# A change to a kernel

A Trainium2 kernel in raw Bass. Each change is traced through the code before it is run; then its result is given, and at the end why.

## The inputs

From the reference program:

~~~python
D_MODEL = 1024
BATCH = 1
SEQ = 1024
DEPTH = 1
N_META = 16
GRID_W = 64
BRANCH_W = D_MODEL // 2
D_MIX = 3 * BRANCH_W
NORM_EPS = 1e-6
NA_HD = 64
NA_HEADS = BRANCH_W // NA_HD
WIN_R = 8
WIN_C = 16
GLA_HEADS = 4
GLA_DV = BRANCH_W // GLA_HEADS
GLA_DK = GLA_DV // 2
GLA_KW = GLA_HEADS * GLA_DK
GLA_LR = 16
GLA_NORMALIZER = 16.0
GLA_CHUNK = 64
GLA_NORM_EPS = 1e-5
RW_N = 64
RW_HEADS = BRANCH_W // RW_N
RW_W_LORA = 64
RW_A_LORA = 64
RW_V_LORA = 32
RW_GN_EPS = 64e-5
CONV_W = 3
NA_COLS = 4 * BRANCH_W
GLA_COLS = 2 * GLA_KW + 2 * BRANCH_W + 2 * GLA_LR
RW_SHIFT_COLS = 3 * BRANCH_W + 2 * RW_W_LORA + 2 * RW_A_LORA
RW_COLS = RW_SHIFT_COLS + BRANCH_W
P_IN = NA_COLS + GLA_COLS + RW_COLS
_first_inputs = first_inputs
_narrow_inputs = first_inputs
DEPTH_2 = 2
N_MIXERS = 2
HEAD_DIM = 64
N_Q_HEADS = D_MODEL // HEAD_DIM
N_KV_HEADS = N_Q_HEADS // 4
GQA_GROUP = N_Q_HEADS // N_KV_HEADS
WINDOW = 128
BLOCK = 128
ROT_DIM = HEAD_DIM // 4
ROPE_THETA = 500000.0
def setup_inputs(seed=0):
    out = dict(first_inputs(seed))
    for name, value in second_inputs(seed + 1).items():
        if name != "x":
            out[name + "_2"] = value
    return out
def setup_inputs(seed=0):
    import zlib
    import numpy as np
    out = dict(_drawn_inputs(seed))
    spreads = {}
    factors = {'attn_sink_2': 64.0, 'lru_b_rgate_2': 55.421, 'lru_b_igate_2': 33.595}
    for name, (base, spread) in spreads.items():
        noise = np.random.default_rng([zlib.crc32(name.encode()), seed]).standard_normal(out[name].shape)
        drawn = base * np.exp(spread * noise) if base else spread * noise
        out[name] = __import__('jax').numpy.asarray(drawn.astype(out[name].dtype))
    for name, factor in factors.items():
        out[name] = (out[name] * factor).astype(out[name].dtype)
    return out
~~~

## The kernel

This version passes the check below. Parts that the changes do not touch are left out, as marked.

~~~python
from contextlib import ExitStack, contextmanager
import numpy as np
import concourse.bass as bass
from concourse import mybir
F32 = mybir.dt.float32
I32 = mybir.dt.int32
U32 = mybir.dt.uint32
ALU = mybir.AluOpType
ACT = mybir.ActivationFunctionType
AX = mybir.AxisListType
P = 128
D = 1024
KD = D // P
SEQ = 1024
META = 16
CH = 64
X0 = CH
M0 = X0 - META
COLS = X0 + SEQ
NT = SEQ // P
NC = SEQ // CH
SPANS = [(M0, 5 * CH + META), (6 * CH, 6 * CH), (12 * CH, 5 * CH)]
SEQ_SPANS = [(X0, 512), (X0 + 512, 512)]
HALVES = [(0, 512), (512, 512)]
BW = 512
NA_COLS, GLA_COLS = 4 * BW, 3 * BW + 32
RW0 = NA_COLS + GLA_COLS
HALF = (slice(0, 64), slice(64, 128))
WIN_R, WIN_C = 8, 16
RPB_R, RPB_C = 2 * WIN_R - 1, 2 * WIN_C - 1
RPB_PAD = CH
NEG = -1e30
RB = 4
DECAY = float(np.exp(-0.5))
ALPHA = 4 ** 0.25
LN_EPS = 1e-5
NE, FF, CAP = 16, 1024, 128
# ... lines 38 to 42 left out
        self.sem, self.n = sem, 0
    def up(self, by=1):
        self.n += by
        return self.sem, by
    def now(self):
        return self.sem, self.n
# ... lines 49 to 59 left out
    def sb(self, name, shape, dt=F32):
        return self.own(name, shape, dt)
    def sem(self, name):
        t = Tally(self.ctx.enter_context(self.nc.semaphore(f"{name}_{self.number}")))
        self.tallies.append(t)
        return t
# ... lines 66 to 68 left out
        for first in [n for n in numbers if n - 1 not in numbers]:
# ... lines 70 to 79 left out
        st = Stage(k, sb, ctx)
# ... lines 81 to 83 left out
    gp, done = k.nc.gpsimd, k.constants_done
# ... lines 85 to 92 left out
        gp.affine_select(out=ap, in_=ap, compare_op=ALU.is_ge, fill=0.0, base=base, pattern=[[col, cols]],
                         channel_multiplier=part).then_inc(*done.up())
# ... lines 95 to 116 left out
        g_in, zeroed = st.sem("norm_g_in"), st.sem("hnT_zeroed")
        squared, meaned, rooted, inverted = st.sem("squared"), st.sem("meaned"), st.sem("rooted"), st.sem("inverted")
        scaled, turned, stored = st.sem("scaled"), st.sem("turned"), st.sem("hnT_stored")
        n = NT + 1
        rows = [P] * NT + [META]
        col = [slice(X0 + t * P, X0 + (t + 1) * P) for t in range(NT)] + [slice(M0, X0)]
        src = [io["x"][0, t * P:(t + 1) * P, :] for t in range(NT)] + [io["meta"]]
        def sync(sp):
            sp.dma_start(gcol[:, :], io["norm_g_cols"]).then_inc(*g_in.up(16))
            for i in range(n):
                if i >= 4:
                    sp.wait_ge(turned.sem, i - 3)
                sp.dma_start(xt[i % 4][0:rows[i], :], src[i]).then_inc(*x_in[i % 4].up(16))
        def gpsimd(gp):
            gp.memset(hnT[:, :, 0:M0], 0.0).then_inc(*zeroed.up())
# ... lines 132 to 181 left out
def project(pe, ps, w, src, spans, banks, out_rows=P):
    for j, (col, n) in enumerate(spans):
        for d in range(KD):
            m = pe.matmul(ps[banks + j][0:out_rows, 0:n], w[:, d, 0:out_rows], src[:, d, col:col + n], start=d == 0,
                          stop=d == KD - 1)
        yield m
# ... lines 188 to 190 left out
def loop(st, n):
    st.restart()
    with st.nc.Fori(0, n) as i:
        yield i
        st.restart()
def attention_branch(k, c, ps, io, hnT, mix, sb):
    nc = k.nc
    with stage(k, sb) as st:
        NP, NR = BW // P, SEQ // CH
        wb = [st.sb(f"w_block{i}", [P, KD, P]) for i in range(4)]
        qT, kT, vT = st.sb("na_q", [P, COLS]), st.sb("na_k", [P, COLS]), st.sb("na_v", [P, COLS])
        gate = st.sb("na_gate", [P, SEQ])
        vt, vm = st.sb("na_v_tiles", [P, NC, P]), st.sb("na_v_meta", [META, P])
        bias = st.sb("na_bias", [P, NP * RPB_R, CH])
# ... lines 205 to 208 left out
        w3 = w_blocks(io["w_in"][0])
        g = st.sem("na_setup")
        bias_in = st.sem("na_bias_in")
        w_in = [st.sem(f"na_w_in{i}") for i in range(4)]
        projected, copied, sig, gated = st.sem("projected"), st.sem("qkv_copied"), st.sem("gate_sigmoid"), st.sem("gated")
# ... lines 214 to 216 left out
        pv, oscaled, oturned, outed = st.sem("pv"), st.sem("o_scaled"), st.sem("o_turned"), st.sem("outed")
        mix_out = st.sem("mix_out")
# ... lines 219 to 253 left out
        def sync(sp, p):
            for j in range(4):
                sp.dma_start(wb[j][:, :, :], w3[:, :, bass.ds(p * P + j * BW, P)]).then_inc(*w_in[j].up(16))
            sp.wait_ge(outed.sem, 2 * NR)
            sp.dma_start(mix[p], oT[:, :]).then_inc(*mix_out.up(16))
            sp.wait_ge(mix_out.sem, 16)
# ... lines 260 to 391 left out
    for d, at in ((0, 0), (1, CH - 1)):
# ... lines 393 to 397 left out
    back = slice(COLS - 1, X0 - 1, -1)
# ... lines 399 to 410 left out
        wb = [st.sb(f"w_block{i}", [P, KD, P]) for i in range(4)]
# ... lines 412 to 414 left out
        up, upb, upp = st.sb("gla_up", [16, 2, 2 * P]), st.sb("gla_up_bias", [P, 2, 2]), st.sb("gla_up_pair", [16, 2, P])
        ng = st.sb("gla_norm", [P, 1])
        gate, o = st.sb("gla_gate", [P, 2, SEQ]), st.sb("gla_out", [P, 2, SEQ])
        lw, cum, tmp, qe, ke = ([st.sb(f"gla_{n}{d}", [P, COLS]) for d in range(2)]
                                for n in ("log_decay", "sums", "tmp", "qe", "ke"))
        dec = [st.sb(f"gla_dec{d}", [P, NC + 1]) for d in range(2)]
        q2, k2, vc, kt, vt, at, ds = ([st.sb(f"gla_{n}{d}", [P, RB, P]) for d in range(2)]
                                      for n in ("q2", "k2", "vc", "kt", "vt", "at", "ds"))
        S = [st.sb(f"gla_state{d}", [P, RB + 1, P]) for d in range(2)]
        w3, base = w_blocks(io["w_in"][0]), NA_COLS
        both = lambda name: [st.sem(f"{name}{d}") for d in range(2)]
        g, small_in = st.sem("gla_setup"), st.sem("gla_small_in")
        w_in = [st.sem(f"gla_w_in{i}") for i in range(4)]
        projected, copied = st.sem("projected"), st.sem("copied")
        paired, ranked, biased = st.sem("up_paired"), both("low_rank"), both("biased")
        lowered, logged, zeroed, logsig, summed = both("lowered"), both("logged"), both("zeroed"), both("log_sigmoid"), both("summed")
        grown, ended, state0, scaled = both("grown"), both("ended"), both("state_zeroed"), st.sem("scaled")
# ... lines 432 to 434 left out
        squared, totalled, meaned, rooted, chain, normed = (both(n) for n in (
            "squared", "totalled", "meaned", "rooted", "norm_chain", "normed"))
        mix_out = st.sem("mix_out")
# ... lines 438 to 463 left out
        def sync(sp, p):
            for j, cols in enumerate((bass.ds(p * P + base, P), bass.ds(p * P + base + 256, P),
                                      bass.ds(p * 256 + base + BW, P), bass.ds(p * 256 + base + BW + P, P))):
                sp.dma_start(wb[j][:, :, :], w3[:, :, cols]).then_inc(*w_in[j].up(16))
            for j, cols in enumerate((bass.ds(p * 256 + base + 2 * BW, P), bass.ds(p * 256 + base + 2 * BW + P, P))):
                sp.wait_ge(projected.sem, 3 * (j + 1))
                sp.dma_start(wb[j][:, :, :], w3[:, :, cols]).then_inc(*w_in[j].up(16))
# ... lines 471 to 551 left out
        def gpsimd(gp, p):
            for d in range(2):
                gp.wait_ge(logged[d].sem, 2)
                gp.memset(lw[d][:, 0:M0], 0.0).then_inc(*zeroed[d].up())
                gp.memset(S[d][:, 0, :], 0.0).then_inc(*state0[d].up())
            gp.memset(o[:, :, :], 0.0).then_inc(*ozero.up())
# ... lines 558 to 683 left out
def rwkv_branch(k, c, ps, io, hnT, mix, sb):
    nc = k.nc
    with stage(k, sb) as st:
        wb = [st.sb(f"w_block{i}", [P, KD, P]) for i in range(3)]
# ... lines 688 to 691 left out
        kt, bt, at, rt = ([full(f"{n}{d}") for d in range(2)] for n in ("kt", "bt", "at", "rt"))
        gate, bonus, y = full("gate", SEQ), full("bonus", SEQ), kx
# ... lines 694 to 706 left out
        S = [st.sb(f"rw_state{d}", [P, P]) for d in range(2)]
        w3 = w_blocks(io["w_in"][0])
        both = lambda name: [st.sem(f"{name}{d}") for d in range(2)]
        g, small_in, small_done = st.sem("rw_setup"), st.sem("rw_small_in"), st.sem("rw_small_done")
        w_in = [st.sem(f"rw_w_in{i}") for i in range(3)]
        projected, copied, mixed_in = st.sem("projected"), st.sem("raw_copied"), st.sem("convolved")
        paired, ranked, lora = st.sem("up_paired"), st.sem("low_rank"), st.sem("lora")
        zeroed, state0, yzero = both("zeroed"), both("state_zeroed"), st.sem("y_zeroed")
        summed, before, grown, ended, alpha_k = (both(n) for n in ("summed", "before", "grown", "ended", "alpha_k"))
        squared, totalled, rooted, vv = st.sem("squared"), st.sem("totalled"), st.sem("rooted"), st.sem("prepared")
# ... lines 717 to 719 left out
        turned, turn_copied, sq, sq_copied, sqt, sqt_copied = (both(n) for n in (
            "turned", "turn_copied", "power", "power_copied", "power_T", "power_T_copied"))
# ... lines 722 to 726 left out
        mix_out = st.sem("mix_out")
# ... lines 728 to 756 left out
        def copy_raw(ac, raw, banks, first):
            for j, (col, n) in enumerate(SPANS):
                ac.wait_ge(projected.sem, 3 * first + j + 1)
                ac.activation(raw[:, 1 + col:1 + col + n], ps[banks + j][:, 0:n], ACT.Copy).then_inc(*copied.up())
# ... lines 761 to 778 left out
        def sync(sp, p):
            for i, j in enumerate((1, 0, 2)):
                sp.dma_start(wb[i][:, :, :], w3[:, :, bass.ds(p * P + RW0 + j * BW, P)]).then_inc(*w_in[i].up(16))
            sp.wait_ge(projected.sem, 3)
            sp.dma_start(wb[0][:, :, :], w3[:, :, bass.ds(p * P + RW0 + 3 * BW + 2 * P, P)]).then_inc(*w_in[0].up(16))
        def gpsimd(gp, p):
            for d in range(2):
                gp.memset(S[d][:, :], 0.0).then_inc(*state0[d].up())
                gp.memset(temps[d][2][:, 0:M0], 0.0).then_inc(*zeroed[d].up())
            gp.wait_ge(vv.sem, 16)
            gp.memset(y[:, 0:SEQ], 0.0).then_inc(*yzero.up())
# ... lines 790 to 1099 left out
        def norm_vector(ve, p):
# ... lines 1101 to 1108 left out
            for i in range(2):
                s, tmp = slice(512 * i, 512 * i + 512), temps[i][0][:, 0:512]
# ... lines 1111 to 1113 left out
                ve.scalar_tensor_tensor(y[:, s], y[:, s], col("ln_g"), tmp, ALU.mult, ALU.mult).then_inc(*n_chain[i].up())
                ve.wait_ge(*n_chain[i].now())
                ve.scalar_tensor_tensor(y[:, s], y[:, s], col("ln_b"), bonus[:, s], ALU.add, ALU.add).then_inc(*n_chain[i].up())
# ... lines 1117 to 1143 left out
def load_out_project(sp, src, blocks, w, wt, xt, src_in, w_in, taken, beside=lambda t: None):
# ... lines 1145 to 1170 left out
def block_one_out(k, ps, io, mix, X, sb):
    nc = k.nc
    with stage(k, sb) as st:
        blocks = 12
# ... lines 1175 to 1179 left out
        src_in, w_in = [st.sem(f"mix_in{i}") for i in range(4)], [st.sem(f"out_w_in{i}") for i in range(6)]
        g_in, h_in, used, taken = st.sem("final_g_in"), [st.sem(f"h_in{i}") for i in range(4)], st.sem("multiplied"), st.sem("added")
        squared, meaned, rooted, inverted, scaled = (st.sem(n) for n in (
            "squared", "meaned", "rooted", "inverted", "scaled"))
        def sync(sp):
            def x_tile(t):
                sp.dma_start(xin[t % 4][:, :], io["x"][0, t * P:(t + 1) * P, :]).then_inc(*h_in[t % 4].up(16))
            sp.dma_start(g[:, :], io["final_norm_g"].partition_broadcast(P)).then_inc(*g_in.up(16))
            load_out_project(sp, mix, blocks, io["w_out"][0], wt, xt, src_in, w_in, taken, x_tile)
        def tensor(pe):
            out_products(pe, ps, blocks, wt, xt, src_in, w_in, used, taken)
        def vector(ve):
            ve.wait_ge(g_in.sem, 16)
            for t in range(NT):
                ve.wait_ge(used.sem, t + 1)
                ve.wait_ge(h_in[t % 4].sem, 16 * (t // 4 + 1))
                if t:
                    ve.wait_ge(squared.sem, t)
                    ve.wait_ge(scaled.sem, t)
                for h in range(2):
                    s = slice(512 * h, 512 * h + 512)
                    ve.tensor_tensor(y[:, s], ps[2 * (t % 4) + h][:, :], xin[t % 4][:, s], ALU.add).then_inc(*taken.up())
                ve.wait_ge(squared.sem, t + 1)
                ve.tensor_scalar(stat[:, 0:1], stat[:, 0:1], 1.0 / D, 1e-6, ALU.mult, ALU.add).then_inc(*meaned.up())
                ve.wait_ge(rooted.sem, t + 1)
                ve.reciprocal(stat[:, 1:2], stat[:, 0:1]).then_inc(*inverted.up())
                ve.wait_ge(inverted.sem, t + 1)
                ve.scalar_tensor_tensor(X[:, t, :], y[:, :], stat[:, 1:2], g[:, :], ALU.mult, ALU.mult).then_inc(*scaled.up())
        def scalar(ac):
            for t in range(NT):
                ac.wait_ge(taken.sem, 2 * (t + 1))
                if t:
                    ac.wait_ge(inverted.sem, t)
                ac.activation(dump[:, :], y[:, :], ACT.Square, accum_out=stat[:, 0:1]).then_inc(*squared.up())
                ac.wait_ge(meaned.sem, t + 1)
                ac.activation(stat[:, 0:1], stat[:, 0:1], ACT.Sqrt).then_inc(*rooted.up())
        sync(nc.sync)
        tensor(nc.tensor)
        vector(nc.vector)
# ... lines 1219 to 1224 stand in the diff
        y, dump, g, b = st.sb("y_tile", [P, D]), st.sb("squares", [P, D]), st.sb("ln_g", [P, D]), st.sb("ln_b", [P, D])
        stat = st.sb("ln_stats", [P, 6])
        src_in, w_in = [st.sem(f"mix_in{i}") for i in range(4)], [st.sem(f"out_w_in{i}") for i in range(4)]
        ln_in, used, taken, totalled, meaned = (st.sem(n) for n in ("ln_in", "multiplied", "added", "totalled", "meaned"))
        squared, varied, rooted, inverted, shifted, normed, scaled, stored = (st.sem(n) for n in (
            "squared", "varied", "rooted", "inverted", "shifted", "normed", "scaled", "stored"))
        def sync(sp):
            sp.dma_start(g[:, :], io["ln_mix_g_2"][layer].partition_broadcast(P)).then_inc(*ln_in.up(16))
            sp.dma_start(b[:, :], io["ln_mix_b_2"][layer].partition_broadcast(P)).then_inc(*ln_in.up(16))
            load_out_project(sp, mix, blocks, w, wt, xt, src_in, w_in, taken)
        def gpsimd(gp):
            gp.wait_ge(ln_in.sem, 32)
            for t in range(NT):
                gp.wait_ge(scaled.sem, t + 1)
                gp.tensor_tensor(X[:, t, :], y[:, :], b[:, :], ALU.add).then_inc(*stored.up())
        def tensor(pe):
            out_products(pe, ps, blocks, wt, xt, src_in, w_in, used, taken)
        def vector(ve):
            ve.wait_ge(ln_in.sem, 32)
            for t in range(NT):
# ... lines 1245 to 1247 left out
                for h in range(2):
                    s = slice(512 * h, 512 * h + 512)
                    ve.scalar_tensor_tensor(y[:, s], X[:, t, s], ALPHA, ps[2 * (t % 4) + h][:, :], ALU.mult, ALU.add,
                                            accum_out=stat[:, 3 + h:4 + h]).then_inc(*taken.up())
# ... lines 1252 to 1263 left out
        def scalar(ac):
            for t in range(NT):
                ac.wait_ge(meaned.sem, t + 1)
                ac.activation(dump[:, :], y[:, :], ACT.Square, bias=stat[:, 0:1],
                              accum_out=stat[:, 1:2]).then_inc(*squared.up())
# ... lines 1269 to 1293 left out
    def scalar(ac):
        for i in range(0, 2 * NT, 2):
            ac.wait_ge(turned.sem, i + 1)
            ac.activation(*part(i), ACT.Copy).then_inc(*even.up())
    def vector(ve):
        for i in range(1, 2 * NT, 2):
            ve.wait_ge(turned.sem, i + 1)
            ve.tensor_copy(*part(i)).then_inc(*odd.up())
# ... lines 1302 to 1304 left out
def windowed_attention(k, c, ps, io, X, mix, sb):
    nc = k.nc
    with stage(k, sb) as st:
        HQ, HK, HD = 16, 4, 64
        BAND = 3 * P
        xT = st.sb("xT", [P, KD, SEQ])
        wb = [st.sb(f"w_block{i}", [P, KD, P]) for i in range(3)]
# ... lines 1312 to 1315 left out
        raw, tmp, oT = st.sb("a_raw", [P, SEQ]), st.sb("a_tmp", [P, SEQ]), st.sb("ao", [P, 2, SEQ])
# ... lines 1317 to 1319 left out
        w3 = w_blocks(io["attn_w_qkv_2"][0])
        g, small_in, wv_in = st.sem("a_setup"), st.sem("a_small_in"), st.sem("a_wv_in")
        w_in = [st.sem(f"a_w_in{i}") for i in range(3)]
        vmade, vtaken, projected, raw_copied, turned, sined, cosined, rotated = (st.sem(n) for n in (
            "v_made", "v_taken", "projected", "raw_copied", "rot_turned", "sined", "cosined", "rotated"))
        v_grouped, scored, chain, maxed, exped, normed, p_turned, p_copied, pv, o_taken = (st.sem(n) for n in (
            "v_grouped", "scored", "chain", "maxed", "exped", "normed", "p_turned", "p_copied", "pv", "o_taken"))
        mix_out = st.sem("mix_out")
# ... lines 1328 to 1365 left out
        def sync(sp, i):
            for half in HALF:
                sp.dma_start(wb[0][:, :, half], w3[:, :, bass.ds(i * HD + HQ * HD, HD)]).then_inc(*w_in[0].up(16))
            for x in range(2):
                sp.dma_start(wb[1 + x][:, :, :], w3[:, :, bass.ds(i * 2 * P + x * P, P)]).then_inc(*w_in[1 + x].up(16))
            sp.wait_ge(o_taken.sem, n)
            sp.dma_start(mix[bass.ds(2 * i, 2), :, :].rearrange("x p t -> p x t"), oT[:, :, :]).then_inc(*mix_out.up(16))
            sp.wait_ge(mix_out.sem, 16)
        def gpsimd(gp, i):
            for b in range(3):
                for j, (col, m) in enumerate(HALVES):
                    s = slice(col, col + m)
                    gp.wait_ge(raw_copied.sem, 2 * b + j + 1)
                    gp.tensor_tensor(outs(b, s), raw[:, s], cos[:, s], ALU.mult).then_inc(*cosined.up())
            gp.tensor_copy(vg[:, :, :], vt[:, :, bass.ds(i * HD, HD)]).then_inc(*v_grouped.up())
# ... lines 1381 to 1419 left out
        def scalar(ac, i):
# ... lines 1421 to 1428 left out
            for k in range(n + 2):
                if k < n:
                    u = items[k][0]
                    ac.wait_ge(maxed.sem, k + 1)
                    for h in range(2):
                        ac.activation(s_sb[u][:, h, :], s_sb[u][:, h, :], ACT.Exp, bias=stat[u][:, 1, h:h + 1],
                                      accum_out=stat[u][:, 3, h:h + 1]).then_inc(*exped.up())
# ... lines 1436 to 1445 left out
        def vector(ve, i):
# ... lines 1447 to 1454 left out
            for k in range(n + 1):
# ... lines 1456 to 1471 left out
                if k >= 1:
# ... lines 1473 to 1478 left out
                    for h in range(2):
                        ve.tensor_scalar(s_sb[u][:, h, :], s_sb[u][:, h, :], stat[u][:, 4, h:h + 1], None,
                                         ALU.mult).then_inc(*normed.up())
        setup_gpsimd(nc.gpsimd)
        setup_sync(nc.sync)
        transpose_x(nc, c, ps, X, xT, st)
        setup_tensor(nc.tensor)
        setup_scalar(nc.scalar)
        with loop(st, HK) as i:
            sync(nc.sync, i)
            gpsimd(nc.gpsimd, i)
            tensor(nc.tensor, i)
            scalar(nc.scalar, i)
            vector(nc.vector, i)
# ... lines 1493 to 1515 stand in the diff
                         (bg[:, 0].rearrange("p a b -> p (a b)"), "lru_b_rgate_2"),
                         (bg[:, 1].rearrange("p a b -> p (a b)"), "lru_b_igate_2"),
# ... lines 1518 to 1527 stand in the diff
            ve.wait_ge(small_in.sem, 80)
            ve.scalar_tensor_tensor(e, L, -1.0, L, ALU.mult, ALU.min).then_inc(*series.up())
            ve.wait_ge(grown.sem, 1)
            ve.tensor_scalar(s, e, 2.0, None, ALU.add).then_inc(*series.up())
            ve.wait_ge(*series.now())
            ve.reciprocal(s, s).then_inc(*series.up())
            ve.wait_ge(*series.now())
            ve.tensor_tensor(s, s, e, ALU.mult).then_inc(*series.up())
            ve.wait_ge(*series.now())
# ... lines 1537 to 1545 stand in the diff
            ve.wait_ge(*series.now())
# ... lines 1547 to 1676 stand in the diff
        x_rows, y_rows = rows
        ring = st.sb("ring", [P, SLABS, 2, HALF_FF])
        spare = [st.sb(f"m_spare{i}", [P, KD, P]) for i in range(4)]
        xg, xs, hs = st.sb("m_picked", [P, D]), st.sb("m_picked_T", [P, D]), st.sb("m_hidden_T", [P, FF])
        hid, ys, wr = st.sb("m_hidden", [P, FF]), st.sb("m_ys", [P, D]), st.sb("m_router", [P, KD, NE])
        affT, top = st.sb("m_aff", [NE, SEQ]), st.sb("m_top", [NE, CAP])
        at, atf = st.sb("m_top_at", [NE, CAP], U32), st.sb("m_top_at_float", [NE, CAP])
        gates, tokens = st.sb("m_gates", [P, NE]), st.sb("m_tokens", [P, NE], I32)
        stat, aff = [st.sb(f"m_st{i}", [P, 6]) for i in range(NT)], [st.sb(f"m_aff_tile{i}", [P, NE]) for i in range(4)]
        landed = [st.sem(f"slab_landed{i}") for i in range(SLABS)]
# ... lines 1687 to 1690 left out
        gathered, scattered = k.swaps[layer]
# ... lines 1692 to 1694 left out
        ln_in, y_in = st.sem("ln_in"), [st.sem(f"y_in{t}") for t in range(NT)]
        total, mean, squared, varied, rooted, flipped, shifted, normed, scaled, stored, out_done = (st.sem(n) for n in (
            "total", "mean", "squared", "varied", "rooted", "flipped", "shifted", "normed", "scaled", "stored", "out_done"))
# ... lines 1698 to 1704 left out
        def sync(sp):
            sp.dma_start(wr[:, :, :], io["moe_w_router_2"][layer].rearrange("(k p) e -> p k e",
                                                                           p=P)).then_inc(*router_in.up(16))
            for e in range(NE):
                for i in range(SLABS):
                    if e:
                        sp.wait_ge(used.sem, SLABS * (e - 1) + i + 1)
                    sp.dma_start(ring[:, i, :, :], slab(e, i)).then_inc(*landed[i].up(16))
# ... lines 1713 to 1783 left out
        def scalar(ac):
            for dst in rows:
                ac.dma_start(dst.rearrange("(t p) d -> p t d", p=P), X[:, :, :]).then_inc(*rows_out.up(16))
            for k in range(NT + 1):
# ... lines 1788 to 1792 left out
                if k >= 1:
                    u = (k - 1) % 4
                    ac.wait_ge(maxed.sem, 2 * k)
                    ac.activation(aff[u][:, :], ps[2 * u][:, 0:NE], ACT.Exp, bias=stat[u][:, 1:2],
                                  accum_out=stat[u][:, 2:3]).then_inc(*exped.up())
# ... lines 1798 to 1973 left out
        ps = [ctx.enter_context(nc.psum_tensor(f"bank{i}", [P, 512], F32)) for i in range(8)]
# ... lines 1975 to 2019 left out
def kernel(**inputs):
# ... lines 2021 to 2024 left out
    io = {name: nc.dram_tensor(f"in_{name}", a.shape, mybir.dt.from_np(a.dtype), kind="ExternalInput").ap()
          for name, a in arrays.items()}
    out = nc.dram_tensor("out", (1, SEQ, D), F32, kind="ExternalOutput").ap()
    mix = nc.dram_tensor("mix", (12, P, SEQ), F32, kind="Internal").ap()
# ... lines 2029 to 2031 left out
~~~

## The check

Each version is built for the chip and then run in the instruction-level simulator with its race detector on. The run must end, and the outputs must be finite and agree with the reference within bounds. A version can fail by a data race, a semaphore race, a deadlock, NaN or inf, wrong values, a read of memory that it has not written, or a refusal by the build. The simulator fills memory that was never written with NaN and refuses most reads of bytes that still belong to an earlier tile. The race detector takes semaphore waits and drains, with what follows from them, as order. Queue order serves between TensorE's matmuls and transposes, except in the row-tile case below; on another engine it does not order a compute instruction's write after an earlier compute instruction's read, whatever the distance. It also counts as data races, when nothing orders them, two engines on one PSUM bank and 32-partition quadrant, reads included; two matmuls from different row tiles of one tiling mode into one bank and quadrant; and two Pool instructions in which different Q7 cores both read or both write the same 16 partitions, the cores being counted from each operand's start partition. A wait on an engine's compute instruction covers its earlier compute instructions. Most reads of SBUF or PSUM bytes last written under another tensor's name are refused, padding included.

## Change 1, to the kernel above

~~~diff
--- before.py
+++ after.py
@@ -1219,6 +1219,8 @@
         scalar(nc.scalar)
 def mixer_out(k, ps, io, mix, blocks, w, layer, X, sb):
     nc = k.nc
+    if layer == 1:
+        return
     with stage(k, sb) as st:
         wt = st.sb("out_w", [P, blocks, D])
         xt = [st.sb(f"out_in{i}", [P, blocks, P]) for i in range(4)]
@@ -1493,23 +1495,32 @@
 def lru(k, c, ps, io, X, mix, sb):
     nc = k.nc
     with stage(k, sb) as st:
-        BLK = 256
-        xT = st.sb("xT", [P, KD, SEQ])
-        wb = [st.sb(f"w_block{i}", [P, KD, P]) for i in range(4)]
-        gate, raw, xc = st.sb("l_gate", [P, 2, SEQ]), st.sb("l_raw", [P, SEQ + 3]), st.sb("l_xc", [P, 2, SEQ])
-        rr, ii, aa, uu, hh = ([st.sb(f"l_{n}{u}", [P, SEQ]) for u in range(4)] for n in ("r", "i", "a", "u", "h"))
+        BLK, N = 256, 4
+        xT, gT = st.sb("xT", [P, KD, SEQ]), st.sb("l_gT", [P, KD, SEQ])
+        wb = [st.sb(f"w_block{i}", [P, KD, P]) for i in range(3)]
         wg = st.sb("l_wg", [P, 2, 2, 2, BLK])
+        raw, xc = st.sb("l_raw", [P, 2, SEQ + 3]), st.sb("l_xc", [P, 2, SEQ])
+        rr, ii, aa = ([st.sb(f"l_{n}{u}", [P, SEQ]) for u in range(4)] for n in "ria")
+        sq = st.sb("l_sq", [P, SEQ])
         cw, cb, bg, lam = st.sb("l_cw", [P, 4, 8]), st.sb("l_cb", [P, 8]), st.sb("l_bg", [P, 2, 2, 8]), st.sb("l_lam", [P, 2, 8])
         sm = [st.sb(f"l_sm{i}", [P, 2, 8]) for i in range(4)]
+        lst, eps = [st.sb(f"ln_stats{i}", [P, 7]) for i in range(2)], st.sb("ln_eps", [P, 1])
+        wide = lambda t: t.rearrange("p k c -> p (k c)")
+        y, ln_g = [wide(wb[0][:, :, :]), wide(wb[1][:, :, :])], wide(wb[2][:, :, :])
+        ln_b = wg[:, :, :, :, :].rearrange("p a b c f -> p (a b c f)")[:, 0:D]
+        wo = xT
         w3 = w_blocks(io["lru_w_in_2"][0])
         small_in, zeroed, series, grown = st.sem("l_small_in"), st.sem("l_zeroed"), st.sem("l_series"), st.sem("l_series_exp")
-        w_in, wg_in = [st.sem(f"l_w_in{i}") for i in range(4)], st.sem("l_wg_in")
+        w_in, wg_in, wo_in, ln_in = [st.sem(f"l_w_in{i}") for i in range(3)], st.sem("l_wg_in"), st.sem("l_wo_in"), st.sem("ln_in")
         projected, raw_copied, convolved, gated_in, gates = (st.sem(n) for n in (
             "projected", "raw_copied", "convolved", "gates_in", "gates"))
-        logged, decayed, moved, tanhed, united, rooted, first, scaled, scanned = (st.sem(n) for n in (
-            "logged", "decayed", "moved", "tanhed", "united", "rooted", "first", "scaled", "scanned"))
-        gsq, gpoly, gsig, gelu, merged, outed, mix_out = (st.sem(n) for n in (
-            "gelu_squared", "gelu_poly", "gelu_sigmoid", "gelu", "merged", "outed", "mix_out"))
+        logged, scaled_in, decayed, tanhed, moved, united, rooted, first, scanned = (st.sem(n) for n in (
+            "logged", "scaled_in", "decayed", "tanhed", "moved", "united", "rooted", "first", "scanned"))
+        gsq, gpoly, gsig, gelu, merged, outed = (st.sem(n) for n in (
+            "gelu_squared", "gelu_poly", "gelu_sigmoid", "gelu", "merged", "outed"))
+        out_made, out_taken, totalled, meaned, squared, l_chain, rstd, shifted, normed, scaled, stored = (st.sem(n) for n in (
+            "out_made", "out_taken", "totalled", "meaned", "squared", "ln_chain", "rstd", "shifted", "normed", "scaled",
+            "stored"))
         lanes = [(x, z) for x in range(2) for z in range(2)]
         def setup_sync(sp):
             for t, n in ((cw[:, :, :].rearrange("p a b -> p (a b)"), "lru_conv_w_2"), (cb[:, :], "lru_conv_b_2"),
@@ -1518,10 +1529,13 @@
                          (lam[:, :, :].rearrange("p a b -> p (a b)"), "lru_lambda_2")):
                 sp.dma_start(t, io[n + "_cols"]).then_inc(*small_in.up(16))
         def setup_gpsimd(gp):
-            gp.memset(raw[:, :], 0.0).then_inc(*zeroed.up())
+            gp.memset(raw[:, :, :], 0.0).then_inc(*zeroed.up())
+            gp.wait_ge(*zeroed.now())
+            gp.memset(eps[:, :], LN_EPS).then_inc(*zeroed.up())
         def setup_scalar(ac):
             ac.wait_ge(series.sem, 1)
             ac.activation(sm[0][:, :, :], sm[0][:, :, :], ACT.Exp).then_inc(*grown.up())
+            ac.wait_ge(zeroed.sem, 2)
         def setup_vector(ve):
             e, s, s2, acc = (x[:, :, :] for x in sm)
             L = lam[:, :, :]
@@ -1537,9 +1551,9 @@
             ve.tensor_tensor(s2, s, s, ALU.mult).then_inc(*series.up())
             ve.wait_ge(*series.now())
             ve.tensor_scalar(acc, s2, 1.0 / 19, None, ALU.mult).then_inc(*series.up())
-            for k in (17, 15, 13, 11, 9, 7, 5, 3):
+            for j in (17, 15, 13, 11, 9, 7, 5, 3):
                 ve.wait_ge(*series.now())
-                ve.scalar_tensor_tensor(acc, acc, 1.0 / k, s2, ALU.add, ALU.mult).then_inc(*series.up())
+                ve.scalar_tensor_tensor(acc, acc, 1.0 / j, s2, ALU.add, ALU.mult).then_inc(*series.up())
             ve.wait_ge(*series.now())
             ve.scalar_tensor_tensor(acc, acc, 1.0, s, ALU.add, ALU.mult).then_inc(*series.up())
             ve.tensor_scalar(L, L, -1.0, 0.0, ALU.mult, ALU.max).then_inc(*series.up())
@@ -1547,130 +1561,265 @@
             ve.scalar_tensor_tensor(L, acc, 2.0, L, ALU.mult, ALU.add).then_inc(*series.up())
             ve.wait_ge(*series.now())
             ve.tensor_scalar(L, L, -8.0, None, ALU.mult).then_inc(*series.up())
-        def sync(sp, n):
-            for x in range(4):
-                col = n * BLK + (x % 2) * P + (D if x < 2 else 0)
-                sp.dma_start(wb[x][:, :, :], w3[:, :, bass.ds(col, P)]).then_inc(*w_in[x].up(16))
-            for q, name in enumerate(("lru_w_rgate_2", "lru_w_igate_2")):
-                for z in range(2):
-                    sp.dma_start(wg[:, q, z], io[name][0, z][n].rearrange("(c p) f -> p c f", p=P)).then_inc(*wg_in.up(16))
-            sp.wait_ge(outed.sem, 2)
-            sp.dma_start(mix[bass.ds(2 * n, 2), :, :].rearrange("x p t -> p x t"), gate[:, :, :]).then_inc(*mix_out.up(16))
-            sp.wait_ge(mix_out.sem, 16)
-        def gpsimd(gp, n):
-            for x in range(2):
-                gp.wait_ge(scanned.sem, 2 * x + 2)
-                gp.tensor_tensor(hh[2 * x][:, :], hh[2 * x][:, :], hh[2 * x + 1][:, :], ALU.add).then_inc(*merged.up())
-        def tensor(pe, n):
-            for x in range(2):
-                pe.wait_ge(w_in[x].sem, 16)
-                for m in project(pe, ps, wb[x], xT, HALVES, 3 * x):
-                    m.then_inc(*projected.up())
-            pe.wait_ge(wg_in.sem, 64)
-            pe.wait_ge(convolved.sem, 8)
-            for q in range(2):
+            ve.wait_ge(*series.now())
+        def sync(sp):
+            def block(m):
+                n, kind, x = m // 4, m // 2 % 2, m % 2
+                col = n * BLK + x * P + (0 if kind else D)
+                if m >= 3:
+                    sp.wait_ge(projected.sem, 2 * (m - 2))
+                sp.dma_start(wb[m % 3][:, :, :], w3[:, :, col:col + P]).then_inc(*w_in[m % 3].up(16))
+            def gate_weights(n):
+                if n:
+                    sp.wait_ge(gated_in.sem, 16 * n)
+                for q, name in enumerate(("lru_w_rgate_2", "lru_w_igate_2")):
+                    for z in range(2):
+                        sp.dma_start(wg[:, q, z], io[name][0, z][n].rearrange("(c p) f -> p c f", p=P)).then_inc(*wg_in.up(16))
+            for m in range(3):
+                block(m)
+            gate_weights(0)
+            for m in range(3, 6):
+                block(m)
+            for n in range(1, N):
+                for m in range(4 * n + 2, min(4 * n + 6, 4 * N)):
+                    block(m)
+                gate_weights(n)
+            sp.wait_ge(projected.sem, 32)
+            out = io["lru_w_out_2"][0].rearrange("(b p) n -> p b n", p=P)
+            for b in range(0, KD, 2):
+                sp.dma_start(wo[:, b:b + 2, :], out[:, b:b + 2, :]).then_inc(*wo_in.up(16))
+            sp.dma_start(ln_g, io["ln_mix_g_2"][1].partition_broadcast(P)).then_inc(*ln_in.up(16))
+            sp.wait_ge(gated_in.sem, 64)
+            sp.dma_start(ln_b, io["ln_mix_b_2"][1].partition_broadcast(P)).then_inc(*ln_in.up(16))
+        def tensor(pe):
+            def blocks(n, kind):
+                for x in range(2):
+                    m = 4 * n + 2 * kind + x
+                    pe.wait_ge(w_in[m % 3].sem, 16 * (m // 3 + 1))
+                    if kind == 0 and n == 1:
+                        pe.wait_ge(raw_copied.sem, 2 * x + 2)
+                    if kind == 0 and n >= 2 and x == 0:
+                        pe.wait_ge(gates.sem, 16 * (n - 1))
+                    if kind == 1 and n:
+                        pe.wait_ge(gelu.sem, 4 * (n - 1) + 2 * x + 2)
+                    for out in project(pe, ps, wb[m % 3], xT, HALVES, 4 * kind + 2 * x):
+                        out.then_inc(*projected.up())
+            def gate_products(n):
+                pe.wait_ge(wg_in.sem, 64 * (n + 1))
+                pe.wait_ge(convolved.sem, 8 * (n + 1))
+                pe.wait_ge(raw_copied.sem, 4 * min(n + 2, N))
                 for u, (x, z) in enumerate(lanes):
-                    for j, (col, m_) in enumerate(HALVES):
-                        if q:
-                            pe.wait_ge(gates.sem, 2 * u + j + 1)
-                        for h in range(2):
-                            m = pe.matmul(ps[2 * u + j][:, :], wg[:, q, z, h, x * P:(x + 1) * P], xc[:, h, col:col + m_],
-                                          start=h == 0, stop=h == 1)
-                        m.then_inc(*gated_in.up())
-            pe.wait_ge(gates.sem, 16)
-            for x in range(2):
-                pe.wait_ge(w_in[2 + x].sem, 16)
-                for m in project(pe, ps, wb[2 + x], xT, HALVES, 3 * x):
-                    m.then_inc(*projected.up())
-        def scalar(ac, n):
-            for x in range(2):
-                for j, (col, m_) in enumerate(HALVES):
-                    ac.wait_ge(projected.sem, 2 * x + j + 1)
-                    if x:
-                        ac.wait_ge(convolved.sem, 4)
-                    ac.activation(raw[:, 2 + col:2 + col + m_], ps[3 * x + j][:, :], ACT.Copy).then_inc(*raw_copied.up())
-            for q, dst in enumerate((rr, ii)):
+                    for q in range(2):
+                        for j, (col, w) in enumerate(HALVES):
+                            s = 2 * (2 * u + q) + j
+                            if s >= 4:
+                                pe.wait_ge(gates.sem, 16 * n + s - 3)
+                            for h in range(2):
+                                out = pe.matmul(ps[s % 4][:, :], wg[:, q, z, h, x * P:(x + 1) * P], xc[:, h, col:col + w],
+                                                start=h == 0, stop=h == 1)
+                            out.then_inc(*gated_in.up())
+            blocks(0, 0)
+            blocks(0, 1)
+            for n in range(N):
+                if n < N - 1:
+                    blocks(n + 1, 0)
+                gate_products(n)
+                if n < N - 1:
+                    blocks(n + 1, 1)
+            pe.wait_ge(gates.sem, 64)
+            pe.wait_ge(wo_in.sem, 64)
+            def out_blocks(t, bs):
+                for h in range(2):
+                    for b in bs:
+                        out = pe.matmul(ps[2 * (t % 4) + h][:, :], gT[:, b, t * P:(t + 1) * P],
+                                        wo[:, b, 512 * h:512 * h + 512], start=b == 0, stop=b == KD - 1)
+                return out
+            pe.wait_ge(outed.sem, 6)
+            for t in range(4):
+                if t == 2:
+                    pe.wait_ge(gelu.sem, 4 * N)
+                out_blocks(t, range(6))
+            pe.wait_ge(outed.sem, 8)
+            for t in range(4):
+                out_blocks(t, range(6, 8)).then_inc(*out_made.up())
+            for t in range(4, NT):
+                pe.wait_ge(out_taken.sem, 2 * (t - 3))
+                out_blocks(t, range(KD)).then_inc(*out_made.up())
+        def scalar(ac):
+            def copy_raw(n):
+                for x in range(2):
+                    if n:
+                        ac.wait_ge(convolved.sem, 8 * (n - 1) + 4 * (x + 1))
+                    for j, (col, w) in enumerate(HALVES):
+                        ac.wait_ge(projected.sem, 8 * n + 2 * x + j + 1)
+                        ac.activation(raw[:, x, 2 + col:2 + col + w], ps[2 * x + j][:, :], ACT.Copy).then_inc(*raw_copied.up())
+            def gelu_square(n):
+                for x in range(2):
+                    for j, (col, w) in enumerate(HALVES):
+                        ac.wait_ge(projected.sem, 8 * n + 4 + 2 * x + j + 1)
+                        ac.activation(gT[:, 2 * n + x, col:col + w], ps[4 + 2 * x + j][:, :], ACT.Square).then_inc(*gsq.up())
+            def gelu_sigmoid(n):
+                for x in range(2):
+                    for j, (col, w) in enumerate(HALVES):
+                        s = slice(col, col + w)
+                        ac.wait_ge(gpoly.sem, 2 * (4 * n + 2 * x + j + 1))
+                        ac.activation(gT[:, 2 * n + x, s], gT[:, 2 * n + x, s], ACT.Sigmoid,
+                                      scale=2 * (2 / np.pi) ** 0.5).then_inc(*gsig.up())
+            def gate_sigmoids(n):
                 for u, (x, z) in enumerate(lanes):
-                    for j, (col, m_) in enumerate(HALVES):
-                        ac.wait_ge(gated_in.sem, 8 * q + 2 * u + j + 1)
-                        ac.activation(dst[u][:, col:col + m_], ps[2 * u + j][:, :], ACT.Sigmoid,
-                                      bias=bg[:, q, z, bass.ds(2 * n + x, 1)]).then_inc(*gates.up())
-            for u in range(4):
-                ac.wait_ge(logged.sem, u + 1)
-                ac.activation(aa[u][:, :], rr[u][:, :], ACT.Exp).then_inc(*decayed.up())
-            for u in range(4):
-                ac.wait_ge(decayed.sem, u + 1)
-                ac.activation(uu[u][:, :], aa[u][:, :], ACT.Square).then_inc(*moved.up())
-                ac.activation(rr[u][:, :], rr[u][:, :], ACT.Tanh).then_inc(*tanhed.up())
-            for u in range(4):
-                ac.wait_ge(united.sem, u + 1)
-                ac.activation(uu[u][:, :], uu[u][:, :], ACT.Sqrt, scale=-1.0).then_inc(*rooted.up())
-            for x in range(2):
-                for j, (col, m_) in enumerate(HALVES):
-                    s, tmp = slice(col, col + m_), uu[2 * x]
-                    ac.wait_ge(projected.sem, 4 + 2 * x + j + 1)
-                    ac.wait_ge(scanned.sem, 4)
-                    ac.activation(tmp[:, s], ps[3 * x + j][:, :], ACT.Square).then_inc(*gsq.up())
-                for j, (col, m_) in enumerate(HALVES):
-                    s, tmp = slice(col, col + m_), uu[2 * x]
-                    ac.wait_ge(gpoly.sem, 2 * (2 * x + j + 1))
-                    ac.activation(tmp[:, s], tmp[:, s], ACT.Sigmoid, scale=2 * (2 / np.pi) ** 0.5).then_inc(*gsig.up())
-        def vector(ve, n):
-            for x in range(2):
-                ve.wait_ge(raw_copied.sem, 2 * x + 2)
-                ve.tensor_scalar(xc[:, x, :], raw[:, 0:SEQ], cw[:, 0, bass.ds(2 * n + x, 1)], cb[:, bass.ds(2 * n + x, 1)],
-                                 ALU.mult, ALU.add).then_inc(*convolved.up())
-                for j in range(1, 4):
-                    ve.wait_ge(*convolved.now())
-                    ve.scalar_tensor_tensor(xc[:, x, :], raw[:, j:j + SEQ], cw[:, j, bass.ds(2 * n + x, 1)], xc[:, x, :],
-                                            ALU.mult, ALU.add).then_inc(*convolved.up())
-            ve.wait_ge(*convolved.now())
-            for u, (x, z) in enumerate(lanes):
-                ve.wait_ge(gates.sem, 8 + 2 * u + 2)
-                ve.tensor_scalar(rr[u][:, :], rr[u][:, :], lam[:, z, bass.ds(2 * n + x, 1)], None,
-                                 ALU.mult).then_inc(*logged.up())
-                ve.tensor_tensor(ii[u][:, :], ii[u][:, :], xc[:, x, :], ALU.mult).then_inc(*scaled.up())
-            for u in range(4):
-                ve.wait_ge(moved.sem, u + 1)
-                ve.wait_ge(tanhed.sem, u + 1)
-                ve.scalar_tensor_tensor(uu[u][:, :], uu[u][:, :], 1.0, rr[u][:, :], ALU.add, ALU.mult).then_inc(*united.up())
-            for u, (x, z) in enumerate(lanes):
-                at = 0 if z == 0 else SEQ - 1
-                back = slice(0, SEQ) if z == 0 else slice(SEQ - 1, None, -1)
-                ve.wait_ge(rooted.sem, u + 1)
-                ve.memset(uu[u][:, at:at + 1], 1.0).then_inc(*first.up())
-                ve.wait_ge(*first.now())
-                ve.wait_ge(scaled.sem, u + 1)
-                ve.tensor_tensor(uu[u][:, :], uu[u][:, :], ii[u][:, :], ALU.mult).then_inc(*first.up())
-                ve.wait_ge(*first.now())
-                ve.tensor_tensor_scan(hh[u][:, back], aa[u][:, back], uu[u][:, back], 0.0, ALU.mult,
-                                      ALU.add).then_inc(*scanned.up())
-            for x in range(2):
-                tmp = uu[2 * x]
-                for j, (col, m_) in enumerate(HALVES):
-                    s, z = slice(col, col + m_), ps[3 * x + j][:, :]
-                    ve.wait_ge(gsq.sem, 2 * x + j + 1)
-                    ve.tensor_scalar(tmp[:, s], tmp[:, s], 0.044715, 1.0, ALU.mult, ALU.add).then_inc(*gpoly.up())
-                    ve.wait_ge(*gpoly.now())
-                    ve.tensor_tensor(tmp[:, s], tmp[:, s], z, ALU.mult).then_inc(*gpoly.up())
-                for j, (col, m_) in enumerate(HALVES):
-                    s, z = slice(col, col + m_), ps[3 * x + j][:, :]
-                    ve.wait_ge(gsig.sem, 2 * x + j + 1)
-                    ve.tensor_tensor(gate[:, x, s], z, tmp[:, s], ALU.mult).then_inc(*gelu.up())
-                ve.wait_ge(*gelu.now())
-                ve.wait_ge(merged.sem, x + 1)
-                ve.tensor_tensor(gate[:, x, :], gate[:, x, :], hh[2 * x][:, :], ALU.mult).then_inc(*outed.up())
+                    if n:
+                        ac.wait_ge(scanned.sem, 4 * (n - 1) + u + 1)
+                        ac.wait_ge(outed.sem, 2 * (n - 1) + x + 1)
+                    for q, dst in enumerate((rr, ii)):
+                        for j, (col, w) in enumerate(HALVES):
+                            s = 2 * (2 * u + q) + j
+                            ac.wait_ge(gated_in.sem, 16 * n + s + 1)
+                            ac.activation(dst[u][:, col:col + w], ps[s % 4][:, :], ACT.Sigmoid,
+                                          bias=bg[:, q, z, 2 * n + x:2 * n + x + 1]).then_inc(*gates.up())
+            def decays(n):
+                for u in range(4):
+                    ac.wait_ge(logged.sem, 4 * n + u + 1)
+                    ac.activation(aa[u][:, :], rr[u][:, :], ACT.Exp).then_inc(*decayed.up())
+                    ac.activation(rr[u][:, :], rr[u][:, :], ACT.Tanh).then_inc(*tanhed.up())
+                    ac.wait_ge(*decayed.now())
+                    if n or u:
+                        ac.wait_ge(united.sem, 4 * n + u)
+                    ac.activation(sq[:, :], aa[u][:, :], ACT.Square).then_inc(*moved.up())
+            def roots(n):
+                for u in range(4):
+                    ac.wait_ge(united.sem, 4 * n + u + 1)
+                    ac.activation(rr[u][:, :], rr[u][:, :], ACT.Sqrt, scale=-1.0).then_inc(*rooted.up())
+            copy_raw(0)
+            gelu_square(0)
+            gelu_sigmoid(0)
+            copy_raw(1)
+            for n in range(N):
+                gate_sigmoids(n)
+                decays(n)
+                if n < N - 1:
+                    gelu_square(n + 1)
+                roots(n)
+                if n < N - 1:
+                    gelu_sigmoid(n + 1)
+                if n < N - 2:
+                    copy_raw(n + 2)
+            ac.preload_act_table_set("natural_log_exp_and_others")
+            for i in range(NT + 1):
+                if i < NT:
+                    s = lst[i % 2]
+                    ac.wait_ge(meaned.sem, i + 1)
+                    ac.activation(sq[:, :], y[i % 2], ACT.Square, bias=s[:, 3:4], accum_out=s[:, 4:5]).then_inc(*squared.up())
+                    ac.wait_ge(*squared.now())
+                    ac.activation(s[:, 4:5], s[:, 4:5], ACT.Ln, bias=eps[:, :], scale=1.0 / D).then_inc(*l_chain.up())
+                    ac.wait_ge(*l_chain.now())
+                    ac.activation(s[:, 5:6], s[:, 4:5], ACT.Exp, scale=-0.5).then_inc(*rstd.up())
+                if i >= 1:
+                    s = lst[(i - 1) % 2]
+                    ac.wait_ge(shifted.sem, i)
+                    ac.activation(y[(i - 1) % 2], y[(i - 1) % 2], ACT.Identity, bias=s[:, 6:7],
+                                  scale=s[:, 5:6]).then_inc(*normed.up())
+        def vector(ve):
+            def convolve(n):
+                for x in range(2):
+                    ve.wait_ge(raw_copied.sem, 4 * n + 2 * x + 2)
+                    if n:
+                        ve.wait_ge(gated_in.sem, 16 * n)
+                    col = 2 * n + x
+                    ve.tensor_scalar(xc[:, x, :], raw[:, x, 0:SEQ], cw[:, 0, col:col + 1], cb[:, col:col + 1], ALU.mult,
+                                     ALU.add).then_inc(*convolved.up())
+                    for j in range(1, 4):
+                        ve.wait_ge(*convolved.now())
+                        ve.scalar_tensor_tensor(xc[:, x, :], raw[:, x, j:j + SEQ], cw[:, j, col:col + 1], xc[:, x, :],
+                                                ALU.mult, ALU.add).then_inc(*convolved.up())
+            def gelu_poly(n):
+                for x in range(2):
+                    for j, (col, w) in enumerate(HALVES):
+                        t = gT[:, 2 * n + x, col:col + w]
+                        ve.wait_ge(gsq.sem, 4 * n + 2 * x + j + 1)
+                        ve.tensor_scalar(t, t, 0.044715, 1.0, ALU.mult, ALU.add).then_inc(*gpoly.up())
+                        ve.wait_ge(*gpoly.now())
+                        ve.tensor_tensor(t, t, ps[4 + 2 * x + j][:, :], ALU.mult).then_inc(*gpoly.up())
+            def gelu_end(n):
+                for x in range(2):
+                    for j, (col, w) in enumerate(HALVES):
+                        t = gT[:, 2 * n + x, col:col + w]
+                        ve.wait_ge(gsig.sem, 4 * n + 2 * x + j + 1)
+                        ve.tensor_tensor(t, ps[4 + 2 * x + j][:, :], t, ALU.mult).then_inc(*gelu.up())
+            convolve(0)
+            gelu_poly(0)
+            gelu_end(0)
+            for n in range(N):
+                for u, (x, z) in enumerate(lanes):
+                    ve.wait_ge(gates.sem, 16 * n + 4 * (u + 1))
+                    ve.tensor_scalar(rr[u][:, :], rr[u][:, :], lam[:, z, 2 * n + x:2 * n + x + 1], None,
+                                     ALU.mult).then_inc(*logged.up())
+                    ve.wait_ge(convolved.sem, 8 * (n + 1))
+                    ve.tensor_tensor(ii[u][:, :], ii[u][:, :], xc[:, x, :], ALU.mult).then_inc(*scaled_in.up())
+                for u in range(4):
+                    ve.wait_ge(moved.sem, 4 * n + u + 1)
+                    ve.wait_ge(tanhed.sem, 4 * n + u + 1)
+                    ve.scalar_tensor_tensor(rr[u][:, :], sq[:, :], 1.0, rr[u][:, :], ALU.add, ALU.mult).then_inc(*united.up())
+                if n < N - 1:
+                    ve.wait_ge(*scaled_in.now())
+                    convolve(n + 1)
+                    gelu_poly(n + 1)
+                for u, (x, z) in enumerate(lanes):
+                    at = 0 if z == 0 else SEQ - 1
+                    back = slice(0, SEQ) if z == 0 else slice(SEQ - 1, None, -1)
+                    ve.wait_ge(rooted.sem, 4 * n + u + 1)
+                    ve.memset(rr[u][:, at:at + 1], 1.0).then_inc(*first.up())
+                    ve.wait_ge(*first.now())
+                    ve.wait_ge(scaled_in.sem, 4 * n + u + 1)
+                    ve.tensor_tensor(ii[u][:, :], rr[u][:, :], ii[u][:, :], ALU.mult).then_inc(*first.up())
+                    ve.wait_ge(*first.now())
+                    ve.tensor_tensor_scan(rr[u][:, back], aa[u][:, back], ii[u][:, back], 0.0, ALU.mult,
+                                          ALU.add).then_inc(*scanned.up())
+                if n < N - 1:
+                    gelu_end(n + 1)
+                for x in range(2):
+                    ve.wait_ge(merged.sem, 2 * n + x + 1)
+                    ve.tensor_tensor(gT[:, 2 * n + x, :], gT[:, 2 * n + x, :], rr[2 * x][:, :], ALU.mult).then_inc(*outed.up())
+            for i in range(NT + 2):
+                if i < NT:
+                    s = lst[i % 2]
+                    ve.wait_ge(out_made.sem, i + 1)
+                    if i >= 2:
+                        ve.wait_ge(stored.sem, i - 1)
+                    for h in range(2):
+                        cols = slice(512 * h, 512 * h + 512)
+                        ve.scalar_tensor_tensor(y[i % 2][:, cols], X[:, i, cols], ALPHA, ps[2 * (i % 4) + h][:, :], ALU.mult,
+                                                ALU.add, accum_out=s[:, h:h + 1]).then_inc(*out_taken.up())
+                    ve.wait_ge(*out_taken.now())
+                    ve.tensor_tensor(s[:, 2:3], s[:, 0:1], s[:, 1:2], ALU.add).then_inc(*totalled.up())
+                    ve.wait_ge(*totalled.now())
+                    ve.tensor_scalar(s[:, 3:4], s[:, 2:3], -1.0 / D, None, ALU.mult).then_inc(*meaned.up())
+                if 1 <= i <= NT:
+                    s = lst[(i - 1) % 2]
+                    if i == 1:
+                        ve.wait_ge(ln_in.sem, 32)
+                    ve.wait_ge(rstd.sem, i)
+                    ve.tensor_tensor(s[:, 6:7], s[:, 3:4], s[:, 5:6], ALU.mult).then_inc(*shifted.up())
+                    ve.wait_ge(normed.sem, i)
+                    ve.tensor_tensor(y[(i - 1) % 2], y[(i - 1) % 2], ln_g, ALU.mult).then_inc(*scaled.up())
+        def gpsimd(gp):
+            for n in range(N):
+                for x in range(2):
+                    gp.wait_ge(scanned.sem, 4 * n + 2 * x + 2)
+                    gp.tensor_tensor(rr[2 * x][:, :], rr[2 * x][:, :], rr[2 * x + 1][:, :], ALU.add).then_inc(*merged.up())
+            gp.wait_ge(ln_in.sem, 32)
+            for t in range(NT):
+                gp.wait_ge(scaled.sem, t + 1)
+                gp.tensor_tensor(X[:, t, :], y[t % 2], ln_b, ALU.add).then_inc(*stored.up())
         setup_sync(nc.sync)
         setup_gpsimd(nc.gpsimd)
         transpose_x(nc, c, ps, X, xT, st)
         setup_scalar(nc.scalar)
         setup_vector(nc.vector)
-        with loop(st, 4) as n:
-            sync(nc.sync, n)
-            gpsimd(nc.gpsimd, n)
-            tensor(nc.tensor, n)
-            scalar(nc.scalar, n)
-            vector(nc.vector, n)
+        sync(nc.sync)
+        gpsimd(nc.gpsimd)
+        tensor(nc.tensor)
+        scalar(nc.scalar)
+        vector(nc.vector)
 def moe(k, c, ps, io, layer, X, rows, out, sb):
     nc = k.nc
     with stage(k, sb) as st:
~~~

### Trace

1. Hunks in order.
 - `mixer_out` returns at once for layer 1, so no stage, buffer or semaphore is made there.
 - The `lru` declarations: `gT`, two-block `raw`, `sq`, `lst`, `eps` are new; `uu`, `hh`, `gate` go. `y`/`ln_g` are views of `wb`, `ln_b` is a view of `wg`, and `wo` is `xT`.
 - Setup: `eps` memset, a Scalar wait on `zeroed` 2, loop variable `k` renamed `j`, and a closing `series` wait.
 - The device loop over n becomes four unrolled trips on all five engines, with running semaphore counts.
 - A fused output projection on banks 0-7 and a layer norm into `X` follow.

2. Space. Old per-partition total: `xT` 32 KiB, `wb` 16, `gate` 8, `raw` 4, `xc` 8, twenty lanes 80, `wg` 8, about 156 KiB. New: 32 + 32 + 12 + 8 + 8 + 8 + 48 + 4 = 152 KiB. The stage shrinks. `ln_b` takes the first 1024 of 2·2·2·256 = 2048 columns of `wg`, which fits.

3. Weight slots. Are `wb` slots overwritten early? `block(m)` for m ≥ 3 waits `projected` 2·(m−2). PE runs m = 0, 1, 2… in order with two increments each, so m = 3 waits 2 (block 0 done) and m = 15 waits 26 (block 12 done). PE waits `w_in[m % 3]` at 16·(m//3+1), for m = 15 that is 96, the sixth load of slot 0. Closed.

4. Sync order against deadlock. Block 13 waits `projected` 22, which is block 10, in `blocks(2, 1)` after `gate_products(1)`. That needs `gate_weights(1)`, issued before block 10, and blocks 8 and 9, also issued earlier. `gate_weights(3)` waits `gated_in` 48 after block 15, and `gate_products(2)` supplies it. No cycle.

5. PSUM banks 0-3. `blocks(1, 0)` waits `raw_copied` 2 and 4; `blocks(2, 0)` waits `gates` 16. In `gate_products`, s ≥ 4 waits `gates` 16n+s−3, the reader of s−4. What of n = 3, where no `blocks` call precedes? Its banks were read last by the sigmoids of n = 2 (`gates` 48). It waits `convolved` 32, and `convolve(3)` stands on Vector after `ve.wait_ge(gates.sem, 16 * n + 4 * (u + 1))` with value 48. The order holds through that chain.

6. Banks 4-7. `blocks(n, 1)` waits `gelu` 4(n−1)+2x+2, after which `gelu_end` has read them; `gelu_square` is ordered through `gsq`, `gpoly`, `gsig`. At the end t = 0, 1 use banks 0-3 after `gates` 64, and t = 2, 3 wait `gelu` 16. Closed.

7. `raw` and `xc`. `copy_raw(1)` waits `convolved` 4 and 8; `copy_raw(2)` waits 12 and 16. `convolve(n)` waits `gated_in` 16n before rewriting `xc`, and Vector's own reads are covered by `ve.wait_ge(*scaled_in.now())`. The zero pads follow from Scalar's wait on `zeroed` 2 before its first copy.

8. Product of `gT` and `rr`: the old `ve.wait_ge(*gelu.now())` is gone. Is that read after write open? `gelu_end(n)` is issued before the scans of trip n. `merged` 2n+x+1 follows Pool's wait on `scanned` of trip n, a later Vector instruction, and a wait on it covers earlier Vector ones. It closes.

9. `decays(n)`, first trip, u = 0, reads on Scalar:
 `ac.wait_ge(logged.sem, 4 * n + u + 1)`
 `ac.activation(aa[u][:, :], rr[u][:, :], ACT.Exp).then_inc(*decayed.up())`
 `ac.activation(rr[u][:, :], rr[u][:, :], ACT.Tanh).then_inc(*tanhed.up())`
 `ac.wait_ge(*decayed.now())`
 Exp reads all 1024 columns of `rr[0]`; Tanh then writes the same bytes in place. What orders the write after Exp's read? The `logged` wait (value 1) precedes both. The `decayed` wait (value 1) comes after Tanh has been issued, and protects only Square's read of `aa[0]`.

10. The old code ran the Exps in one loop, then in the next `ac.wait_ge(decayed.sem, u + 1)` stood before both Square and Tanh, so it covered Exp's read of `rr[u]`. The new order puts Tanh ahead of that wait. Does queue order help? Strict FIFO for Scalar concerns issue; the Trainium skill's ScalarE page measures back-to-back ACTIVATEs overlapping by about 93 ns. The stated check does not take queue order on Scalar as ordering a write after an earlier read, whatever the distance. Nothing else lies between the two, so the pair is unordered.

11. Middle and last trips: u = 1, n = 0 is alike, its wait on `united` 1 also coming after Tanh. u = 3, n = 3 waits `logged` 16, then Exp and Tanh adjacent, then `decayed` 16. All sixteen pairs have the hazard.

12. Remaining `decays` accesses: `sq` is rewritten only after `united` 4n+u, which covers Vector's read. `roots` writes `rr` after `united` 4n+u+1. `gate_sigmoids` waits `scanned` and `outed` before refilling `rr`, `ii`, and hence before `aa` is rewritten.

13. Tail. `wo` loads wait `projected` 32, so `xT` is free; PE waits `wo_in` 64 for four DMAs. `y[0]` and `y[1]` are first written after `out_made` 1. For i ≥ 2 Vector waits `stored` i−1, tile i−2 finished, so `lst` and `y` are reusable. `sq` as dump is ordered by `squared`. `ln_g` and `ln_b` are awaited at 32. The definition of `preload_act_table_set` is not printed, and nothing rests on it.

14. Weighing: counts, banks and space hold in the printed lines. The single fault found is Exp's read of `rr[u]` against Tanh's in-place write with the `decayed` wait placed after it. It does not depend on data or schedule and is met in the first trip, before any output value is compared. The forecast is a data race on SBUF reported at `rr[0]`.

Verdict before the run: it fails with a data race (chance of passing: 4 in 100).

### Result

The version passed the check. It also gave the right result on a Trainium2 chip.

## Why change 1 passed

A near version failed with a data race:

~~~text
PsumBankConflict: PSUM bank conflict (core 0): PE WRITE(bank0) and the earlier Activation READ(bank0) both use PSUM bank 0, partitions 0-31, and nothing orders them: the earlier instruction is Activation instruction #1777 and engine PE is only synchronized with Activation instructions through #1775.
Prior Instruction I-10484 : ACT Activation wait:S[projected_11]>=1 out=[dt.float32@l_raw_11_set+2:[[2054, 128], [1, 512]]] in=[dt.float32@bank0_set:[[512, 128], [1, 512]], 0, 1, 0] func=ActivationFunctionType.Copy  update:S[raw_copied_11]++1
[cut]
~~~

From that version to this one:

~~~diff
--- before.py
+++ after.py
@@ -1597,4 +1597,6 @@
                     m = 4 * n + 2 * kind + x
                     pe.wait_ge(w_in[m % 3].sem, 16 * (m // 3 + 1))
+                    if kind == 0 and n == 1:
+                        pe.wait_ge(raw_copied.sem, 2 * x + 2)
                     if kind == 0 and n >= 2 and x == 0:
                         pe.wait_ge(gates.sem, 16 * (n - 1))
~~~

The easiest place to break is PE's second use of banks 0-3. `blocks(1, 0)` runs before `gate_products(0)`, so no `gates` count exists yet to show that Scalar has read the first raw projections. `w_in` only shows that weights have landed.

The new line `pe.wait_ge(raw_copied.sem, 2 * x + 2)`, taken at `kind == 0 and n == 1`, waits for 2 before banks 0-1 are rewritten and for 4 before banks 2-3. These counts are exactly the four copies of `copy_raw(0)`.

The near version lacks it. Its message names Scalar's read of `bank0`, waiting on `projected_11` at 1 and raising `raw_copied_11`, which is the first copy of `copy_raw(0)`. PE was ordered only through #1775, and the reader is #1777. The message does not name the matmul; likely it is the first of `blocks(1, 0)`.

Later trips are held by `pe.wait_ge(gates.sem, 16 * (n - 1))`, whose sigmoids follow `copy_raw(n - 1)` on Scalar. In `gate_products`, `4 * min(n + 2, N)` gives 8, 12, 16, 16. The rule is the stated check: two engines on one PSUM bank and quadrant need an order, reads included. The PSUM page gives the same hazard for the chip.

The trace in hindsight. Steps 9 to 11 and the ranking in step 14 were wrong as a forecast. Step 9 held that `ACT.Tanh`, writing `rr[u]` in place, had nothing ordering it after the read by `ACT.Exp`, since `ac.wait_ge(*decayed.now())` follows both. The lines are quoted correctly, and step 10 applied the stated rule on a write after an earlier read literally. The run reported nothing there.

What satisfied the detector is not shown: the printed code has no wait between the pair, so the stated rule and the result disagree here. The assumption was that an in-place write directly behind a read on Scalar is always reported. Step 10's overlap of about 93 ns does not show that a byte is overwritten before it is read. The right result on the chip is one run and does not prove the pair ordered.

Step 5 did visit the near version's place, with the right counts 2 and 4. The other recounted numbers in steps 2 to 8 hold.

To carry over. When a loop is unrolled and PSUM banks are reused across trips, find for the first reuse the wait that covers the other engine's last read; a count that starts only later, such as `gates`, cannot serve the first trip.
